# A change to a kernel

A Trainium2 kernel in Tile. Each change is traced through the code before it is run; then its result is given, and at the end why.

## The inputs

From the reference program:

~~~python
D_MODEL = 2048
BATCH = 1
SEQ = 256
DEPTH = 1
HEAD_DIM = 128
N_ATTN_HEADS = 8
ATTN_W = N_ATTN_HEADS * HEAD_DIM
DILATED_PATTERNS = ((128, 1), (512, 4), (2048, 16))
BAND_BLOCK = 128
N_GLA_HEADS = 4
GLA_DK = 128
GLA_DV = 256
GLA_KW = N_GLA_HEADS * GLA_DK
GLA_VW = N_GLA_HEADS * GLA_DV
GLA_GATE_RANK = 16
GLA_TAU = 16.0
GLA_CHUNK = 64
MIX_COLS = 3 * ATTN_W + 2 * GLA_KW + 2 * GLA_VW + GLA_GATE_RANK
N_MEM = 256
N_XATTN_HEADS = 4
XATTN_W = N_XATTN_HEADS * HEAD_DIM
D_FF = 5632
ROPE_THETA = 10000.0
EPS = 1e-6
NEG = -1e30
kernel_name = "hybrid_dilated_gla_macaron_layer"
_drawn_inputs = setup_inputs
def setup_inputs(seed: int = 0) -> dict:
    key = jax.random.key(seed)
    ks = iter(jax.random.split(key, 32))
    L = DEPTH
    def w(shape, fan_in):
        return jax.random.normal(next(ks), shape, jnp.float32) * (fan_in ** -0.5)
    def gain(shape):
        return 1.0 + 0.02 * jax.random.normal(next(ks), shape, jnp.float32)
    return {
        "x": jax.random.normal(next(ks), (BATCH, SEQ, D_MODEL), jnp.float32),
        "mem": jax.random.normal(next(ks), (BATCH, N_MEM, D_MODEL), jnp.float32),
        "ffn1_norm": gain((L, D_MODEL)),
        "ffn1_w_gate": w((L, D_MODEL, D_FF), D_MODEL),
        "ffn1_w_up": w((L, D_MODEL, D_FF), D_MODEL),
        "ffn1_w_down": w((L, D_FF, D_MODEL), D_FF),
        "mix_norm": gain((L, D_MODEL)),
        "w_in": w((L, D_MODEL, MIX_COLS), D_MODEL),
        "attn_q_norm": gain((L, HEAD_DIM)),
        "attn_k_norm": gain((L, HEAD_DIM)),
        "gla_w_gate2": w((L, GLA_GATE_RANK, GLA_KW), GLA_GATE_RANK),
        "gla_b_gate2": 0.01 * jax.random.normal(next(ks), (L, GLA_KW), jnp.float32),
        "gla_out_norm": gain((L, GLA_DV)),
        "w_out": w((L, ATTN_W + GLA_VW, D_MODEL), ATTN_W + GLA_VW),
        "xattn_norm": gain((L, D_MODEL)),
        "mem_norm": gain((L, D_MODEL)),
        "xattn_w_q": w((L, D_MODEL, XATTN_W), D_MODEL),
        "xattn_w_k": w((L, D_MODEL, XATTN_W), D_MODEL),
        "xattn_w_v": w((L, D_MODEL, XATTN_W), D_MODEL),
        "xattn_q_norm": gain((L, HEAD_DIM)),
        "xattn_k_norm": gain((L, HEAD_DIM)),
        "xattn_w_o": w((L, XATTN_W, D_MODEL), XATTN_W),
        "ffn2_norm": gain((L, D_MODEL)),
        "ffn2_w_gate": w((L, D_MODEL, D_FF), D_MODEL),
        "ffn2_w_up": w((L, D_MODEL, D_FF), D_MODEL),
        "ffn2_w_down": w((L, D_FF, D_MODEL), D_FF),
    }
def setup_inputs(seed=0):
    import zlib
    import numpy as np
    out = dict(_drawn_inputs(seed))
    spreads = {}
    factors = {'ffn1_norm': 5.372,
     'mix_norm': 3.38,
     'attn_q_norm': 8.0,
     'attn_k_norm': 8.0,
     'gla_b_gate2': 8.0,
     'gla_out_norm': 7.755,
     'xattn_norm': 8.0,
     'mem_norm': 8.0,
     'xattn_q_norm': 8.0,
     'xattn_k_norm': 8.0,
     'ffn2_norm': 7.815}
    for name, (base, spread) in spreads.items():
        noise = np.random.default_rng([zlib.crc32(name.encode()), seed]).standard_normal(out[name].shape)
        drawn = base * np.exp(spread * noise) if base else spread * noise
        out[name] = __import__('jax').numpy.asarray(drawn.astype(out[name].dtype))
    for name, factor in factors.items():
        out[name] = (out[name] * factor).astype(out[name].dtype)
    return out
~~~

## The kernel

This version passes the check below.

~~~python
from contextlib import ExitStack
import concourse.bass as bass
import concourse.tile as tile
from concourse import mybir
from concourse.masks import make_identity
from concourse._compat import with_exitstack
F32 = mybir.dt.float32
F32R = mybir.dt.float32r
U32 = mybir.dt.uint32
AF = mybir.ActivationFunctionType
ALU = mybir.AluOpType
AX = mybir.AxisListType
PSUM = bass.MemoryType.PSUM
P = 128
S = 256
TT = S // P
D = 2048
NC = D // 512
FF = 5632
NF = FF // 512
EPS = 1e-6
NEG = 1e30
HD = 128
CH = 64
WPRI = 200
WARM = 10
WB = 4
PR0 = 10
PR1 = 9
ATT = 4
XK = 7
MEML = 3
SCD = 1
SCI = 1
ROPE = 8
XPRI = 170
MEM0 = 2
MEMS = 3
UB = 34
SB = 6
FRAW = 3
FWB = 3
PARTS = ((0, 1, 2, 3), (4, 5, 6, 7), (8, 9, 10))
@with_exitstack
def layer_kernel(ctx: ExitStack, tc: tile.TileContext, A: dict, out: bass.AP):
    nc = tc.nc
    V, SC, G, PE, SY = nc.vector, nc.scalar, nc.gpsimd, nc.tensor, nc.sync
    con = ctx.enter_context(tc.tile_pool(name="con", bufs=1))
    wp = ctx.enter_context(tc.tile_pool(name="wp", bufs=3))
    sp = ctx.enter_context(tc.tile_pool(name="sp", bufs=SB))
    st = ctx.enter_context(tc.tile_pool(name="st", bufs=16))
    pa = ctx.enter_context(tc.tile_pool(name="pa", bufs=4, space=PSUM))
    pm = ctx.enter_context(tc.tile_pool(name="pm", bufs=4, space=PSUM))
    phase = {}
    def open_phase(name, half_step):
        phase.update(half_step=half_step, loads=0,
                     pool=tc.alloc_tile_pool(name=name, bufs=1, reuse_waits="tile"))
    def close_phase():
        phase["pool"].release()
    def U(shape, dt, name):
        return phase["pool"].tile(shape, dt, tag="u", name=name, bufs=UB)
    def FT(tag, bufs, shape, dt, name):
        return phase["pool"].tile(shape, dt, tag=tag, name=name, bufs=bufs)
    def W2(shape, name, dt=F32):
        return sp.tile(shape, dt, tag="w", name=name)
    def ST(n, name):
        return st.tile([P, n], F32, tag="st", name=name)
    def PM(shape, name):
        return pm.tile(shape, F32, tag="ps", name=name)
    pend = []
    def later(n, fn):
        pend.append([n, fn])
    def tick():
        due = []
        for e in pend:
            e[0] -= 1
            if e[0] <= 0:
                due.append(e)
        for e in due:
            pend.remove(e)
            e[1]()
    gain = con.tile([P, 82], F32, name="gain")
    xload, wload = [], []
    open_phase("half1", True)
    with tc.high_priority(100000):
        SY.dma_start(gain, A["gains"])
        for g in range(3):
            raw = wp.tile([P, 4, 512], F32, tag="raw", name="raw")
            wload.append(raw)
            step = 2 if g else 1
            xr = FT("h", 8, [P, 4, S], F32, "xr")
            xload.append(xr)
            for k in range(0, 4, step):
                SY.dma_start(xr[:, k:k + step], A["xT"][g, :, k:k + step])
                SY.dma_start(raw[:, k:k + step], A["ffn1_w_gate"][0, g, :, k:k + step])
    xs = [con.tile([P, TT, 512], F32, name=f"x{c}") for c in range(NC)]
    def load(W, c, g):
        if wload:
            return wload.pop(0)
        kn, n = W.shape[-2:]
        with tc.high_priority(WPRI):
            phase["loads"] += 1
            if phase["half_step"] and phase["loads"] % 2:
                raw = FT("raw", FRAW, [P, kn, n], F32, "raw")
            else:
                raw = wp.tile([P, kn, n], F32, tag="raw", name="raw")
            SY.dma_start(raw, W[c, g])
        return raw
    def split(wh, wl, src):
        SC.copy(wh, src)
        V.tensor_sub(wl, src, wh.bitcast(F32))
    def wgroup(W, c, g, fine=None):
        raw = load(W, c, g)
        n = W.shape[-1]
        kn = W.shape[-2]
        whole = phase["half_step"]
        m = kn if whole else kn // 2
        for h in range(1 if whole else 2):
            with tc.high_priority(WPRI):
                wh, wl = (FT(x, FWB if whole else WB, [P, m, n], F32R, x) for x in ("wh", "wl"))
                for i in range(m if fine else 1):
                    d = slice(i, i + 1) if fine else slice(0, m)
                    if fine:
                        fine(m * h + i)
                    split(wh[:, d], wl[:, d], raw[:, m * h + d.start:m * h + d.stop])
            ks = [(kn * g + m * h + kk, wh[:, kk], wl[:, kk]) for kk in range(m)]
            for i in range(0, m, kn // 2):
                yield ks[i:i + kn // 2]
    def mm3(acc, lhs, half, first, last, ts=range(TT), seeded=False):
        for t in ts:
            for i, (k, wh, wl) in enumerate(half):
                lh, ll = lhs(k, t)
                PE.matmul(acc[t], lh, wh, start=first and i == 0, stop=False, skip_group_check=seeded)
                PE.matmul(acc[t], lh, wl, start=False, stop=False, skip_group_check=seeded)
                PE.matmul(acc[t], ll, wh, start=False, stop=last and i == len(half) - 1, skip_group_check=seeded)
    def sums_of(ga, gb, put):
        (ah, al), (bh, bl) = ga, gb
        fa, fb = (FT("h", 8, [P, 4, S], F32, n) for n in ("fa", "fb"))
        V.tensor_add(fa, ah.bitcast(F32), al.bitcast(F32))
        V.tensor_add(fb, bh.bitcast(F32), bl.bitcast(F32))
        t0, t1 = slice(0, P), slice(P, S)
        sa, sb = (FT("h", 8, [P, 2, 4, P], F32, n) for n in ("sa", "sb"))
        V.tensor_sub(sa[:, 0], fa[:, :, t1], fb[:, :, t1])
        V.tensor_sub(sa[:, 1], sa[:, 0], fa[:, :, t0])
        V.tensor_sub(sb[:, 0], fa[:, :, t0], fa[:, :, t1])
        V.tensor_add(sb[:, 1], fb[:, :, t0], sa[:, 1])
        for i, x in enumerate((sa, sb)):
            split(*put(i), x)
    def product(acc, lhs, w, start):
        wh, wl = w
        first = start
        for i, j, w in ((0, 0, wh), (1, 0, wh), (0, 1, wl)):
            for k in range(4):
                PE.matmul(acc, lhs(k)[i], w[:, k], start=first, stop=j == 1 and k == 3, skip_group_check=not start)
                first = False
        tick()
    def strassen(Wl, cl, Wr, cr, lhs, ab, sums, groups):
        a, b = ab
        ral, rar = load(Wl, cl, a), load(Wr, cr, a)
        rbr, rbl = load(Wr, cr, b), load(Wl, cl, b)
        def parts(src):
            with tc.high_priority(WPRI):
                wh, wl = (FT(x, FWB, [P, 4, 512], F32R, x) for x in ("wh", "wl"))
                split(wh, wl, src)
            return wh, wl
        def add(dst, x, y):
            with tc.high_priority(WPRI):
                V.tensor_add(dst, x, y)
        def accumulate(dst, x):
            with tc.high_priority(WPRI):
                G.dma_start(dst, x, accum_op=ALU.add)
        def of(g, t):
            return lambda k: lhs(4 * g + k, t)
        def s_(i):
            return lambda k: tuple(x[:, i, k] for x in sums)
        x, y = PM([P, 512], "x"), PM([P, 512], "y")
        c0l, c0r, c1r = (pa.tile([P, 512], F32, tag="acc", name="acc") for _ in range(3))
        product(x, of(a, 0), parts(ral), True)
        with tc.high_priority(WPRI):
            SC.copy(c0l, x)
        add(ral, ral, rar)
        accumulate(rar, rbr)
        product(y, s_(0), parts(ral), True)
        with tc.high_priority(WPRI):
            ys = W2([P, 512], "ys")
            SC.copy(ys, y)
        add(ral, ral, rbr)
        product(x, s_(1), parts(ral), False)
        with tc.high_priority(WPRI):
            V.tensor_sub(c0r, ys, x)
        product(c0l, of(b, 0), parts(rbl), False)
        accumulate(ral, rbl)
        product(x, s_(2), parts(rar), False)
        with tc.high_priority(WPRI):
            V.tensor_sub(c1r, ys, x)
        product(c0r, s_(3), parts(rbr), False)
        accs = ((c0l, x), (c0r, c1r))
        for i, g in enumerate(groups):
            for acc, W, c in zip(accs, (Wl, Wr), (cl, cr)):
                for h, half in enumerate(wgroup(W, c, g)):
                    mm3(acc, lhs, half, False, i == len(groups) - 1 and h == 1, seeded=True)
                    tick()
                if i == 0 and W is Wl and c == cl:
                    product(x, of(b, 1), parts(ral), False)
        return accs
    def proj(W, c, lhs, groups, fine=None, last=False):
        n = W.shape[-1]
        acc = [pa.tile([P, n], F32, tag="acc", name="acc") for _ in range(TT)]
        groups = list(groups)
        for i, g in enumerate(groups):
            if fine and i:
                fine(4 * i)
            if last and i == len(groups) - 1:
                both = [w for half in wgroup(W, c, g) for w in half]
                for t in range(TT):
                    mm3(acc, lhs, both, i == 0, True, (t,))
                break
            for h, half in enumerate(wgroup(W, c, g, fine if i == 0 else None)):
                mm3(acc, lhs, half, i == 0 and h == 0, i == len(groups) - 1 and h == 1)
                tick()
        return acc
    def split_from_psum(hi, lo, ps):
        SC.copy(hi, ps)
        V.tensor_sub(lo, ps, hi.bitcast(F32))
    xT = {}
    def xtiles(c):
        hi = con.tile([P, 4, S], F32R, name=f"xTh{c}", tag=f"xTh{c}")
        lo = con.tile([P, 4, S], F32R, name=f"xTl{c}", tag=f"xTl{c}")
        xT[c] = (hi, lo)
        return hi, lo
    def packed_load(src, k0, n):
        xr = U([P, n, S], F32, "xr")
        SY.dma_start(xr, src[k0 // 4, :, k0 % 4:k0 % 4 + n])
        return xr
    def packed(xr, k0, n, hi, lo, g0):
        if n == 1:
            SC.activation(xr[:, 0], xr[:, 0], AF.Copy, scale=gain[:, g0 + k0:g0 + k0 + 1])
        else:
            G.tensor_tensor(xr, xr, gain[:, g0 + k0:g0 + k0 + n].unsqueeze(2).broadcast_to([P, n, S]), op=ALU.mult)
        SC.copy(hi, xr)
        V.tensor_sub(lo, xr, hi.bitcast(F32))
    def sumsq(c, src, ss):
        for t in range(TT):
            junk = W2([P, 512], "junk")
            SC.activation(junk, src[:, t], AF.Square, accum_out=ss[:, t, c:c + 1])
    def norm_chunk(c, src, g0, ss):
        sumsq(c, src, ss)
        def turn():
            hi, lo = xtiles(c)
            for t in range(TT):
                tp = PM([P, 4, P], "tp")
                for j in range(4):
                    PE.transpose(tp[:, j], src[:, t, j * P:(j + 1) * P], ident)
                xg = W2([P, 4, P], "xg")
                V.tensor_tensor(xg, tp, gain[:, g0 + 4 * c:g0 + 4 * c + 4].unsqueeze(2).broadcast_to([P, 4, P]),
                                op=ALU.mult)
                sl = slice(t * P, (t + 1) * P)
                SC.copy(hi[:, :, sl], xg)
                V.tensor_sub(lo[:, :, sl], xg, hi[:, :, sl].bitcast(F32))
        later(1, turn)
    def lhs_x(k, t):
        hi, lo = xT[k // 4]
        sl = slice(t * P, (t + 1) * P)
        return hi[:, k % 4, sl], lo[:, k % 4, sl]
    def rpow(dst, src):
        G.tensor_tensor(dst, src, mhalf[:, :src.shape[1]], op=ALU.pow)
    def rstd_of(ss, name):
        tot = ST(TT, name + "t")
        V.tensor_reduce(tot, ss, axis=AX.X, op=ALU.add)
        ms = ST(TT, name + "m")
        V.tensor_scalar(ms, tot, 1.0 / D, EPS, op0=ALU.mult, op1=ALU.add)
        r = con.tile([P, TT], F32, name=name)
        rpow(r, ms)
        return r
    def new_ss(name):
        return con.tile([P, TT, NC], F32, name=name)
    def ffn(pre, r, after, fine=None, last=False):
        wg, wu, wd = (A[f"{pre}_w_{n}"] for n in ("gate", "up", "down"))
        hT = {}
        def turn(f, hs):
            hi, lo = (FT("h", 8, [P, 4, S], F32R, n) for n in ("hTh", "hTl"))
            for t in range(TT):
                tp = PM([P, 4, P], "tp")
                for j in range(4):
                    PE.transpose(tp[:, j], hs[t][:, j * P:(j + 1) * P], ident)
                sl = slice(t * P, (t + 1) * P)
                split_from_psum(hi[:, :, sl], lo[:, :, sl], tp)
            hT[f] = (hi, lo)
        def lhs_h(k, t):
            sl = slice(t * P, (t + 1) * P)
            return tuple(p[:, k % 4, sl] for p in hT[k // 4])
        sums = None
        for part in PARTS:
            for f in part:
                if sums is None:
                    gate = proj(wg, f, lhs_x, range(4), fine)
                    if callable(r):
                        r = r()
                else:
                    gate, upv = strassen(wg, f, wu, f, lhs_x, (0, 1), sums, (2, 3))
                sg = []
                with tc.high_priority(WPRI):
                    for t in range(TT):
                        s = W2([P, 512], "sg")
                        SC.activation(s, gate[t], AF.Silu, scale=r[:, t:t + 1])
                        sg.append(s)
                if sums is None:
                    upv = proj(wu, f, lhs_x, range(4))
                hs = []
                with tc.high_priority(WPRI):
                    for t in range(TT):
                        h = W2([P, 512], "h")
                        V.scalar_tensor_tensor(h, upv[t], r[:, t:t + 1], sg[t], op0=ALU.mult, op1=ALU.mult)
                        hs.append(h)
                later(2, lambda f=f, hs=hs: turn(f, hs))
                if sums is None:
                    sums = tuple(FT(n, 1, [P, 4, 4, P], F32R, n) for n in ("sh", "sl"))
                    with tc.high_priority(WPRI):
                        sums_of(xT[0], xT[1], lambda i: tuple(p[:, 2 * i:2 * i + 2] for p in sums))
            end = part is PARTS[-1]
            for c in range(NC):
                acc = proj(wd, c, lhs_h, part, last=last and end and c == NC - 1)
                for t in range(TT):
                    V.scalar_tensor_tensor(xs[c][:, t], acc[t], 0.5, xs[c][:, t], op0=ALU.mult, op1=ALU.add)
                if end:
                    after(c)
    def head_scale(acc, r, r2, t, scale_in, sign, name):
        sq = W2([P, 4, HD], "sq")
        SC.activation(sq, acc.rearrange("p (h d) -> p h d", d=HD), AF.Square)
        ss = ST(4, name + "s")
        V.tensor_reduce(ss, sq, axis=AX.X, op=ALU.add)
        ms = ST(4, name + "m")
        a, b = (1.0, HD * EPS) if scale_in else (1.0 / HD, EPS)
        V.tensor_scalar(ms, ss, r2[:, t:t + 1], None, op0=ALU.mult)
        V.tensor_scalar(ms, ms, a, b, op0=ALU.mult, op1=ALU.add)
        rs = ST(4, name + "r")
        rpow(rs, ms)
        f = ST(4, name + "f")
        V.tensor_scalar(f, rs, r[:, t:t + 1], sign, op0=ALU.mult, op1=ALU.mult)
        return f
    def squared(r, name):
        r2 = con.tile([P, TT], F32, name=name)
        V.tensor_mul(r2, r, r)
        return r2
    mhalf = con.tile([P, P], F32, name="mhalf")
    V.memset(mhalf, -0.5)
    warm = ST(1, "warm")
    SC.activation(warm, mhalf[:, 0:1], AF.Silu)
    wps = PM([P, P], "wps")
    for i in range(WARM):
        PE.matmul(wps, mhalf, mhalf, start=True, stop=True)
    ident = con.tile([P, P], F32, name="ident")
    make_identity(nc, ident)
    def first(k):
        if k < 4:
            if k == 0:
                xtiles(0)
            hi, lo = xT[0]
            packed(xload[0][:, k:k + 1], k, 1, hi[:, k:k + 1], lo[:, k:k + 1], 0)
            if k == 3:
                xload.pop(0)
        else:
            with tc.high_priority(WPRI):
                hi, lo = xtiles(k // 4)
                if xload:
                    xr = xload.pop(0)
                else:
                    xr = FT("h", 8, [P, 4, S], F32, "xr")
                    SY.dma_start(xr, A["xT"][k // 4])
                for j in (0, 2):
                    packed(xr[:, j:j + 2], k + j, 2, hi[:, j:j + 2], lo[:, j:j + 2], 0)
    def load_x():
        ss1 = new_ss("ss1")
        for c in range(NC):
            with tc.high_priority(XPRI - 34 * c):
                SY.dma_start(xs[c], A["x"][0, :, c * 512:(c + 1) * 512].rearrange("(t p) d -> p t d", p=P))
            sumsq(c, xs[c], ss1)
        return rstd_of(ss1, "r1")
    ss2 = new_ss("ss2")
    ffn("ffn1", load_x, lambda c: norm_chunk(c, xs[c], 16, ss2), fine=first)
    r2 = rstd_of(ss2, "r2")
    close_phase()
    open_phase("middle", False)
    win = A["w_in"]
    r2sq = squared(r2, "r2sq")
    rq = con.tile([P, TT], F32, name="rq")
    V.tensor_scalar(rq, r2, float(HD) ** -0.5, None, op0=ALU.mult)
    graw = U([P, 16, 16], F32, "graw")
    SY.dma_start(graw, A["w_rank"])
    ghl = U([P, 16, 32], F32R, "ghl")
    SC.copy(ghl[:, :, 0:16], graw)
    V.tensor_sub(ghl[:, :, 16:32], graw, ghl[:, :, 0:16].bitcast(F32))
    wg2 = U([33, 512], F32, "wg2")
    SY.dma_start(wg2, A["w_rank2"])
    glrT = U([33, S], F32, "glrT")
    G.memset(glrT[32:33, :], 1.0)
    keep = U([P, P], F32, "keep")
    G.memset(keep, 1.0)
    G.memset(keep.rearrange("p (c j) -> p c j", j=CH)[:, :, 0:1], 0.0)
    hm = con.tile([P, 2], F32, name="hm")
    G.memset(hm, 0.0)
    G.memset(hm[0:CH, 0:1], 1.0)
    G.memset(hm[CH:P, 1:2], 1.0)
    cm = U([P, P], U32, "cm")
    SY.dma_start(cm, A["c_chunk"])
    gon = U([P, 256], F32, "gon")
    SY.dma_start(gon, A["gla_out_norm"][0].partition_broadcast(P))
    cnt = U([P, 384], F32, "cnt")
    SY.dma_start(cnt, A["c_count"])
    off = U([P, 384], F32, "off")
    SY.dma_start(off, A["c_mask"])
    def per_t(name):
        return [U([P, 4, P], F32, name) for _ in range(TT)]
    eb, enb, edec = per_t("eb"), per_t("enb"), per_t("edec")
    qeT, keT, kdT = per_t("qeT"), per_t("keT"), per_t("kdT")
    def gated(which, c):
        acc = proj(win, c, lhs_x, range(4))
        sc_ = []
        for t in range(TT):
            qs = U([P, 512], F32, "qs")
            SC.activation(qs, acc[t], AF.Copy, scale=(rq if which == "q" else r2)[:, t:t + 1])
            sc_.append(qs)
        def turn():
            for t in range(TT):
                tp = PM([P, 4, P], "tp")
                for j in range(4):
                    PE.transpose(tp[:, j], sc_[t][:, j * P:(j + 1) * P], ident)
                if which == "q":
                    V.tensor_mul(qeT[t], tp, eb[t])
                else:
                    V.tensor_mul(keT[t], tp, enb[t])
                    V.tensor_mul(kdT[t], tp, edec[t])
        return turn
    q_turn = gated("q", 6)
    r2b = con.tile([P, TT, 32], F32, name="r2b")
    V.tensor_copy(r2b, r2.unsqueeze(2).broadcast_to([P, TT, 32]))
    gps = PM([32, S], "gps")
    for k in range(16):
        hi, lo = xT[k // 4]
        PE.matmul(gps, ghl[:, k], hi[:, k % 4], start=(k == 0), stop=False)
        PE.matmul(gps, ghl[:, k], lo[:, k % 4], start=False, stop=(k == 15))
    rps = PM([32, S], "rps")
    for t in range(TT):
        PE.matmul(rps[:, t * P:(t + 1) * P], r2b[:, t], ident, start=True, stop=True)
    rrow = W2([32, S], "rrow")
    SC.copy(rrow, rps)
    V.tensor_mul(glrT[0:32, :], gps, rrow)
    def decays():
        zps, lzs = [], []
        for t in range(TT):
            zp = PM([P, 4, P], "zp")
            for h in range(4):
                PE.matmul(zp[:, h], wg2[:, h * P:(h + 1) * P], glrT[:, t * P:(t + 1) * P], start=True, stop=True)
            zps.append(zp)
        for t in range(TT):
            lz = U([P, 4, P], F32, "lz")
            SC.activation(lz, zps[t], AF.Abs)
            lzs.append(lz)
        for t in range(TT):
            SC.activation(lzs[t], lzs[t], AF.Exp, scale=-1.0)
        for t in range(TT):
            SC.activation(lzs[t], lzs[t], AF.Ln, bias=1.0)
        for t in range(TT):
            la = U([P, 4, P], F32, "la")
            V.scalar_tensor_tensor(la, zps[t], 0.0, lzs[t], op0=ALU.min, op1=ALU.subtract)
            cb = U([P, 4, P], F32, "cb")
            for h in range(4):
                V.tensor_tensor_scan(cb[:, h], keep, la[:, h], 0.0, op0=ALU.mult, op1=ALU.add)
            cb4 = cb.rearrange("p h (c j) -> p (h c) j", j=CH)
            bd = U([P, 8, CH], F32, "bd")
            V.tensor_tensor(bd, cb4[:, :, CH - 1:CH].broadcast_to([P, 8, CH]), cb4, op=ALU.subtract)
            SC.activation(eb[t], cb, AF.Exp, scale=1.0 / 16.0)
            SC.activation(enb[t], cb, AF.Exp, scale=-1.0 / 16.0)
            SC.activation(edec[t].rearrange("p h (c j) -> p (h c) j", j=CH), bd, AF.Exp, scale=1.0 / 16.0)
    later(1, decays)
    later(7, q_turn)
    k_turn = gated("k", 7)
    kd = []
    def kd_turn():
        for t in range(TT):
            tp = PM([P, 4, P], "tp")
            for j in range(4):
                PE.transpose(tp[:, j], kdT[t][:, j], ident)
            for c in range(2 if t == 0 else 1):
                k_ = U([P, 4, P], F32, "kd")
                SC.activation(k_, tp, AF.Copy, scale=hm[:, c:c + 1])
                kd.append(k_)
    at = per_t("at")
    for t in range(TT):
        G.memset(at[t], 0.0)
    def gated_scores():
        for t in range(TT):
            ap = PM([P, 4, P], "ap")
            for h in range(4):
                PE.matmul(ap[:, h], keT[t][:, h], qeT[t][:, h], start=True, stop=True)
            V.copy_predicated(at[t], cm.unsqueeze(1).broadcast_to([P, 4, P]), ap)
    later(1, k_turn)
    later(3, gated_scores)
    later(4, kd_turn)
    vg = [[U([P, 512], F32, "vg") for _ in range(TT)] for _ in range(2)]
    og = [[U([P, 512], F32, "og") for _ in range(TT)] for _ in range(2)]
    sts = {}
    orr = {}
    def states(p2):
        for c in range(3):
            t, j = c // 2, c % 2
            dsp = PM([P, 2, 256], "dsp")
            for hh in range(2):
                PE.matmul(dsp[:, hh], kd[c][:, 2 * p2 + hh], vg[p2][t][:, hh * 256:hh * 256 + 256], start=True, stop=True)
            sh = U([P, 2, 256], F32, "sh")
            if c == 0:
                SC.copy(sh, dsp)
            else:
                for hh in range(2):
                    V.scalar_tensor_tensor(sh[:, hh], sts[p2, c - 1][:, hh],
                                           eb[t][:, 2 * p2 + hh, j * CH + CH - 1:j * CH + CH], dsp[:, hh],
                                           op0=ALU.mult, op1=ALU.add)
            sts[p2, c] = sh
    def outputs(p2):
        oss = ST(4, "oss")
        for t in range(TT):
            op = PM([P, 2, 256], "op")
            for hh in range(2):
                h = 2 * p2 + hh
                PE.matmul(op[:, hh], at[t][:, h], vg[p2][t][:, hh * 256:hh * 256 + 256], start=True, stop=True)
                for c in (2 * t, 2 * t + 1):
                    if c:
                        rows = slice((c % 2) * CH, (c % 2) * CH + CH)
                        PE.matmul(op[rows, hh], qeT[t][:, h, rows], sts[p2, c - 1][:, hh], start=False,
                                  stop=False, skip_group_check=True)
            SC.copy(og[p2][t], op.rearrange("p a b -> p (a b)"))
            for hh in range(2):
                junk = W2([P, 256], "junk")
                SC.activation(junk, og[p2][t][:, hh * 256:hh * 256 + 256], AF.Square,
                              accum_out=oss[:, 2 * t + hh:2 * t + hh + 1])
        om = ST(4, "om")
        V.tensor_scalar(om, oss, 1.0 / 256, EPS, op0=ALU.mult, op1=ALU.add)
        rr = con.tile([P, 4], F32, name=f"orr{p2}")
        rpow(rr, om)
        orr[p2] = rr
    for p2 in range(2):
        acc = proj(win, 8 + p2, lhs_x, range(4))
        for t in range(TT):
            SC.activation(vg[p2][t], acc[t], AF.Copy, scale=r2[:, t:t + 1])
        later(1, lambda p2=p2: states(p2))
        later(3, lambda p2=p2: outputs(p2))
    mT = {}
    def gate_turn(p2, o2s):
        for t in range(TT):
            hi = U([P, 4, P], F32R, "mTh")
            lo = U([P, 4, P], F32R, "mTl")
            tp = PM([P, 4, P], "tp")
            for j in range(4):
                PE.transpose(tp[:, j], o2s[t][:, j * P:(j + 1) * P], ident)
            split_from_psum(hi, lo, tp)
            mT[2 + p2, t] = (hi, lo)
    for p2 in range(2):
        acc = proj(win, 10 + p2, lhs_x, range(4))
        o2s = []
        for t in range(TT):
            sr = W2([P, 2, 256], "sr")
            SC.activation(sr, acc[t].rearrange("p (a b) -> p a b", b=256), AF.Silu, scale=r2[:, t:t + 1])
            gs_ = W2([P, 2, 256], "gsr")
            G.tensor_tensor(gs_, sr, gon.unsqueeze(1).broadcast_to([P, 2, 256]), op=ALU.mult)
            o2 = U([P, 512], F32, "o2")
            for hh in range(2):
                vs = slice(hh * 256, hh * 256 + 256)
                V.scalar_tensor_tensor(o2[:, vs], og[p2][t][:, vs], orr[p2][:, 2 * t + hh:2 * t + hh + 1], gs_[:, hh],
                                       op0=ALU.mult, op1=ALU.mult)
            o2s.append(o2)
        later(2, lambda p2=p2, o2s=o2s: gate_turn(p2, o2s))
    gb = W2([P, 4, HD], "gb")
    SY.dma_start(gb.rearrange("p a d -> p (a d)"), A["rope_gains"].partition_broadcast(P))
    tab = per_t("tab")
    for t in range(TT):
        SY.dma_start(tab[t], A["c_rope"][t * P:(t + 1) * P])
        G.tensor_tensor(tab[t], tab[t], gb, op=ALU.mult)
    T = {}
    pn = {}
    def roped(which, g, i, c):
        acc = proj(win, c, lhs_x, range(4))
        qns = []
        for t in range(TT):
            f = head_scale(acc[t], r2, r2sq, t, which == "q", 1.0, which)
            un = W2([P, 4, 2, 64], "un")
            for h in range(4):
                SC.activation(un[:, h].rearrange("p s d -> p (s d)"), acc[t][:, h * HD:(h + 1) * HD], AF.Copy,
                              scale=f[:, h:h + 1])
            a_ = tab[t][:, 2 * i].unsqueeze(1).broadcast_to([P, 4, HD])
            t1 = W2([P, 4, HD], "t1")
            G.tensor_tensor(t1, un.rearrange("p h s d -> p h (s d)"), a_, op=ALU.mult)
            t2 = W2([P, 4, 2, 64], "t2")
            for s in range(2):
                b_ = tab[t][:, 2 * i + 1, 64 * s:64 * s + 64].unsqueeze(1).broadcast_to([P, 4, 64])
                V.tensor_tensor(t2[:, :, s], un[:, :, 1 - s], b_, op=ALU.mult)
            qn = U([P, 4, HD], F32, "qn")
            V.tensor_add(qn, t1, t2.rearrange("p h s d -> p h (s d)"))
            qns.append(qn)
        def turn():
            for h0 in (0, 2):
                tp = PM([P, 2, TT, P], "tp")
                for j in range(2):
                    for t in range(TT):
                        PE.transpose(tp[:, j, t], qns[t][:, h0 + j], ident)
                dst = U([P, 2, S], F32, which + "T")
                SC.copy(dst, tp.rearrange("p a t d -> p a (t d)"))
                T[which, g, h0] = dst
        later(ROPE, turn)
    def scores(g, h0):
        qT, kT = T["q", g, h0], T["k", g, h0]
        for j in range(2):
            h = h0 + j
            sc = PM([P, 384], "sc")
            PE.matmul(sc[:, 0:128], qT[:, j, 0:128], kT[:, j, 0:128], start=True, stop=True)
            PE.matmul(sc[:, 128:384], qT[:, j, 128:256], kT[:, j, :], start=True, stop=True)
            s_ = W2([P, 384], "s_")
            mn = ST(2, "mn")
            den = ST(2, "den")
            p_ = W2([P, 384], "p_")
            pc = U([P, 384], F32, "pc")
            for t, sl in ((0, slice(0, 128)), (1, slice(128, 384))):
                V.tensor_tensor_reduce(s_[:, sl], sc[:, sl], off[:, sl], 1.0, 3e38, ALU.add, ALU.min, mn[:, t:t + 1])
                SC.activation(p_[:, sl], s_[:, sl], AF.Exp, bias=mn[:, t:t + 1], scale=-1.0)
                V.scalar_tensor_tensor(pc[:, sl], p_[:, sl], 1.0, cnt[:, sl], op0=ALU.mult, op1=ALU.mult,
                                       accum_out=den[:, t:t + 1])
            rd = ST(2, "rd")
            V.reciprocal(rd, den)
            for t, sl in ((0, slice(0, 128)), (1, slice(128, 384))):
                SC.activation(pc[:, sl], pc[:, sl], AF.Copy, scale=rd[:, t:t + 1])
            pn[g, h] = pc
    def probs_turn(g):
        for h in range(4):
            tp = PM([P, 3, P], "tp")
            for j in range(3):
                PE.transpose(tp[:, j], pn[g, h][:, j * P:(j + 1) * P], ident)
            pT = U([P, 3, P], F32, "pT")
            SC.copy(pT, tp)
            pn[g, h] = pT
    def attend(g, va):
        for h0 in (0, 2):
            hi = U([P, 2, S], F32R, "mTh")
            lo = U([P, 2, S], F32R, "mTl")
            op = PM([P, 2, S], "op")
            for j in range(2):
                h = h0 + j
                hs = slice(h * HD, (h + 1) * HD)
                PE.matmul(op[:, j], va[0][:, hs], pn[g, h][:, 0:2].rearrange("p a b -> p (a b)"), start=True, stop=False)
                PE.matmul(op[:, j, 128:256], va[1][:, hs], pn[g, h][:, 2], start=False, stop=True)
            split_from_psum(hi, lo, op)
            mT[g, "h", h0] = (hi, lo)
    def values(g):
        acc = proj(win, 4 + g, lhs_x, range(4))
        va = []
        for t in range(TT):
            v_ = U([P, 512], F32, "va")
            SC.activation(v_, acc[t], AF.Copy, scale=r2[:, t:t + 1])
            va.append(v_)
        later(ATT, lambda: attend(g, va))
    def lhs_m(k, t):
        g = k // 4
        if g >= 2:
            return tuple(p[:, k % 4] for p in mT[g, t])
        return tuple(p[:, k % 2, t * P:(t + 1) * P] for p in mT[g, "h", k % 4 // 2 * 2])
    roped("q", 0, 0, 0)
    roped("k", 0, 1, 2)
    later(ROPE + SCD, lambda: scores(0, 0))
    later(ROPE + SCD + SCI, lambda: scores(0, 2))
    roped("q", 1, 0, 1)
    later(PR0, lambda: probs_turn(0))
    roped("k", 1, 1, 3)
    later(ROPE + SCD, lambda: scores(1, 0))
    later(ROPE + SCD + SCI, lambda: scores(1, 2))
    ssm = new_ss("ssm")
    mm = {}
    def mem_chunk(c):
        xrs = [packed_load(A["memT"], 4 * c + j, 2) for j in (0, 2)]
        def split():
            for j in (0, 2):
                hi = U([P, 2, S], F32R, "memh")
                lo = U([P, 2, S], F32R, "meml")
                packed(xrs[j // 2], 4 * c + j, 2, hi, lo, 48)
                mm[2 * c + j // 2] = (hi, lo)
        later(MEML, split)
    def mem_sq(c):
        for t in range(TT):
            mr = U([P, 512], F32, "mr")
            SY.dma_start(mr, A["mem"][0, t * P:(t + 1) * P, c * 512:(c + 1) * 512])
            junk = W2([P, 512], "junk")
            SC.activation(junk, mr, AF.Square, accum_out=ssm[:, t, c:c + 1])
    def lhs_mem(k, t):
        return tuple(p[:, k % 2, t * P:(t + 1) * P] for p in mm[k // 2])
    for c in range(NC):
        later(MEM0 + MEMS * c, lambda c=c: mem_chunk(c))
    values(0)
    later(PR1, lambda: probs_turn(1))
    values(1)
    for c in range(NC):
        later(1 + c, lambda c=c: mem_sq(c))
    def heads_T(acc, r, rsq, which, gcol, n):
        uns = []
        for t in range(TT):
            f = head_scale(acc[t], r, rsq, t, which == "q", -1.0 if which == "q" else 1.0, "x" + which)
            un = U([P, 4, HD], F32, "un")
            for h in range(4):
                SC.activation(un[:, h], acc[t][:, h * HD:(h + 1) * HD], AF.Copy, scale=f[:, h:h + 1])
            uns.append(un)
        def turn():
            for h0 in (0, 2):
                tp = PM([P, 2, TT, P], "tp")
                for j in range(2):
                    for t in range(TT):
                        PE.transpose(tp[:, j, t], uns[t][:, h0 + j], ident)
                dst = U([P, 2, S], F32, which + "T")
                SC.activation(dst, tp.rearrange("p a t d -> p a (t d)"), AF.Copy, scale=gain[:, gcol:gcol + 1])
                T["x" + which, h0] = dst
        later(n, turn)
    acc = proj(A["xattn_w_k"], 0, lhs_mem, range(4))
    rm = rstd_of(ssm, "rm")
    rmsq = squared(rm, "rmsq")
    heads_T(acc, rm, rmsq, "k", 81, XK)
    ss3 = new_ss("ss3")
    for c in range(NC):
        acc = proj(A["w_out"], c, lhs_m, (2, 3, 0, 1))
        for t in range(TT):
            V.tensor_add(xs[c][:, t], acc[t], xs[c][:, t])
        norm_chunk(c, xs[c], 32, ss3)
    r3 = rstd_of(ss3, "r3")
    r3sq = squared(r3, "r3sq")
    acc = proj(A["xattn_w_q"], 0, lhs_x, range(4))
    heads_T(acc, r3, r3sq, "q", 80, 3)
    xp = {}
    def xscores(h0):
        for h in (h0, h0 + 1):
            sc = PM([P, TT, S], "sc")
            for t in range(TT):
                PE.matmul(sc[:, t], T["xq", h0][:, h - h0, t * P:(t + 1) * P], T["xk", h0][:, h - h0], start=True, stop=True)
            mn = ST(2, "mn")
            V.tensor_reduce(mn, sc, axis=AX.X, op=ALU.min)
            den = ST(2, "den")
            p_ = U([P, TT, S], F32, "p_")
            for t in range(TT):
                SC.activation(p_[:, t], sc[:, t], AF.Exp, bias=mn[:, t:t + 1], scale=-1.0, accum_out=den[:, t:t + 1])
            rd = ST(2, "rd")
            V.reciprocal(rd, den)
            for t in range(TT):
                V.tensor_scalar(p_[:, t], p_[:, t], rd[:, t:t + 1], None, op0=ALU.mult)
            xp[h] = p_
    def xprobs_turn(h0):
        for h in (h0, h0 + 1):
            tp = PM([P, 2, TT, P], "tp")
            for t in range(TT):
                for j in range(2):
                    PE.transpose(tp[:, j, t], xp[h][:, t, j * P:(j + 1) * P], ident)
            pT = U([P, 2, S], F32, "pT")
            SC.copy(pT, tp.rearrange("p a b c -> p a (b c)"))
            xp[h] = pT
    later(4, lambda: xscores(0))
    later(5, lambda: xscores(2))
    later(6, lambda: xprobs_turn(0))
    later(7, lambda: xprobs_turn(2))
    ox = {}
    def xattend(h0, vm):
        hi = U([P, 2, S], F32R, "oh")
        lo = U([P, 2, S], F32R, "ol")
        op = PM([P, 2, S], "op")
        for a in range(2):
            for j in range(2):
                PE.matmul(op[:, a], vm[:, j, a * HD:(a + 1) * HD], xp[h0 + a][:, j], start=(j == 0), stop=(j == 1))
        split_from_psum(hi, lo, op)
        ox[h0 // 2] = (hi, lo)
    def lhs_o(k, t):
        return tuple(p[:, k % 2, t * P:(t + 1) * P] for p in ox[k // 2])
    for hv in range(2):
        acc = proj(A["xattn_w_v"], hv, lhs_mem, range(2))
        vm = U([P, TT, 256], F32, "vm")
        for t in range(TT):
            SC.activation(vm[:, t], acc[t], AF.Copy, scale=rm[:, t:t + 1])
        later(3 if hv == 0 else 1, lambda hv=hv, vm=vm: xattend(2 * hv, vm))
    ss4 = new_ss("ss4")
    wo = A["xattn_w_o"]
    for c in range(0, NC, 2):
        pair = (c, c + 1)
        acc = {d: [pa.tile([P, 512], F32, tag="acc", name="acc") for _ in range(TT)] for d in pair}
        gens = {d: wgroup(wo, d, 0) for d in pair}
        for h in range(2):
            for d in pair:
                mm3(acc[d], lhs_o, next(gens[d]), h == 0, h == 1)
                tick()
        for d in pair:
            for t in range(TT):
                V.tensor_add(xs[d][:, t], acc[d][t], xs[d][:, t])
            norm_chunk(d, xs[d], 64, ss4)
    r4 = rstd_of(ss4, "r4")
    close_phase()
    def store(c):
        for t in range(TT):
            SC.dma_start(out[0, t * P:(t + 1) * P, c * 512:(c + 1) * 512], xs[c][:, t])
    open_phase("half2", True)
    ffn("ffn2", r4, store, last=True)
    close_phase()
    assert not pend
def _pack(w, n=512):
    import numpy as np
    w = np.asarray(w)
    kn = 2048 // n
    K, N = w.shape
    return np.ascontiguousarray(w.reshape(K // (P * kn), kn, P, N // n, n).transpose(3, 0, 2, 1, 4))
def _columns(x):
    import numpy as np
    return np.ascontiguousarray(np.asarray(x).T.reshape(NC, 4, P, S).transpose(0, 2, 1, 3))
def _layouts(a):
    import numpy as np
    a = {k: np.asarray(v) for k, v in a.items()}
    r = {"x": a["x"], "mem": a["mem"], "xT": _columns(a["x"][0]), "memT": _columns(a["mem"][0])}
    for n in ("ffn1_w_gate", "ffn1_w_up", "ffn1_w_down", "w_out", "xattn_w_q", "xattn_w_k", "xattn_w_o",
              "ffn2_w_gate", "ffn2_w_up", "ffn2_w_down"):
        r[n] = _pack(a[n][0])
    r["xattn_w_v"] = _pack(a["xattn_w_v"][0], 256)
    r["w_in"] = _pack(a["w_in"][0][:, :6144])
    r["w_rank"] = np.ascontiguousarray(a["w_in"][0][:, 6144:].reshape(16, P, 16).transpose(1, 0, 2))
    r["w_rank2"] = np.concatenate([a["gla_w_gate2"][0], a["gla_w_gate2"][0], a["gla_b_gate2"]], axis=0)
    cols = [a[n][0].reshape(16, P).T for n in ("ffn1_norm", "mix_norm", "xattn_norm", "mem_norm", "ffn2_norm")]
    cols += [a[n].T for n in ("xattn_q_norm", "xattn_k_norm")]
    r["gains"] = np.ascontiguousarray(np.concatenate(cols, axis=1))
    r["gla_out_norm"] = a["gla_out_norm"]
    g = []
    for n in ("attn_q_norm", "attn_k_norm"):
        v = a[n][0]
        g += [v, v[64:], v[:64]]
    r["rope_gains"] = np.concatenate(g)
    return r
def _constants():
    import numpy as np
    half = HD // 2
    inv = np.float32(10000.0) ** (-np.arange(half, dtype=np.float32) / np.float32(half))
    ang = np.arange(S, dtype=np.float32)[:, None] * inv.astype(np.float32)[None, :]
    cos, sin = np.cos(ang), np.sin(ang)
    a, b = np.concatenate([cos, cos], 1), np.concatenate([-sin, sin], 1)
    rope = np.stack([-a, -b, a, b], axis=1).astype(np.float32)
    i, j = np.arange(S)[:, None], np.arange(S)[None, :]
    cnt = np.zeros((S, S), np.float32)
    for w, r in ((128, 1), (512, 4), (2048, 16)):
        cnt += (j <= i) & ((i - j) % r == 0) & ((i - j) // r <= w // r)
    cnt = np.concatenate([cnt[:P, :P], cnt[P:]], axis=1)
    mask = np.where(cnt > 0, 0.0, NEG).astype(np.float32)
    k, q = np.arange(P)[:, None], np.arange(P)[None, :]
    chunk = ((k <= q) & (k // CH == q // CH)).astype(np.uint32)
    return {"c_rope": rope, "c_count": cnt, "c_mask": mask, "c_chunk": chunk}
def kernel(**inputs):
    import numpy as _np
    import concourse.bacc as _bacc
    import concourse.tile as _tile
    from concourse import mybir as _mybir
    from concourse.bass_utils import run_bass_kernel_spmd as _run
    nc = _bacc.Bacc("TRN2", target_bir_lowering=False, num_devices=1)
    arrays, args = {}, {}
    for name, a in list(_layouts(inputs).items()) + list(_constants().items()):
        a = _np.ascontiguousarray(a)
        arrays[f"in_{name}_dram"] = a
        args[name] = nc.dram_tensor(f"in_{name}_dram", a.shape, _mybir.dt.from_np(a.dtype), kind="ExternalInput").ap()
    out = nc.dram_tensor("out_0_dram", (1, S, D), F32, kind="ExternalOutput").ap()
    with _tile.TileContext(nc) as tc:
        layer_kernel(tc, args, out)
    r = _run(nc, [arrays], core_ids=[0])
    return r.results[0]["out_0_dram"]
~~~

## The check

Each version is built for the chip and then run in the instruction-level simulator with its race detector on. The run must end, and the outputs must be finite and agree with the reference within bounds. A version can fail by a data race, a semaphore race, a deadlock, NaN or inf, wrong values, a read of memory that it has not written, or a refusal by the build. The simulator fills memory that was never written with NaN and refuses most reads of bytes that still belong to an earlier tile. Tile gives a tile its slot at its first write; tiles of one tag take their slots in the order in which the code first writes them, while other ready work may be reordered; a deadlock over slots is found when the kernel is built. The race detector takes semaphore waits and drains, with what follows from them, as order. Queue order serves between TensorE's matmuls and transposes, except in the row-tile case below; on another engine it does not order a compute instruction's write after an earlier compute instruction's read, whatever the distance. It also counts as data races, when nothing orders them, two engines on one PSUM bank and 32-partition quadrant, reads included; two matmuls from different row tiles of one tiling mode into one bank and quadrant; and two Pool instructions in which different Q7 cores both read or both write the same 16 partitions, the cores being counted from each operand's start partition. A wait on an engine's compute instruction covers its earlier compute instructions. Most reads of SBUF or PSUM bytes last written under another tensor's name are refused, padding included.

## Change 1, to the kernel above

~~~diff
--- before.py
+++ after.py
@@ -24,7 +24,6 @@
 CH = 64
 WPRI = 200
 WARM = 10
-WB = 4
 PR0 = 10
 PR1 = 9
 ATT = 4
@@ -36,7 +35,7 @@
 XPRI = 170
 MEM0 = 2
 MEMS = 3
-UB = 34
+UB = 36
 SB = 6
 FRAW = 3
 FWB = 3
@@ -47,6 +46,7 @@
     V, SC, G, PE, SY = nc.vector, nc.scalar, nc.gpsimd, nc.tensor, nc.sync
     con = ctx.enter_context(tc.tile_pool(name="con", bufs=1))
     wp = ctx.enter_context(tc.tile_pool(name="wp", bufs=3))
+    ws = ctx.enter_context(tc.tile_pool(name="ws", bufs=FWB))
     sp = ctx.enter_context(tc.tile_pool(name="sp", bufs=SB))
     st = ctx.enter_context(tc.tile_pool(name="st", bufs=16))
     pa = ctx.enter_context(tc.tile_pool(name="pa", bufs=4, space=PSUM))
@@ -109,23 +109,22 @@
     def split(wh, wl, src):
         SC.copy(wh, src)
         V.tensor_sub(wl, src, wh.bitcast(F32))
+    def split_tiles(kn, n):
+        return tuple(ws.tile([P, kn, n], F32R, tag=x, name=x) for x in ("wh", "wl"))
     def wgroup(W, c, g, fine=None):
         raw = load(W, c, g)
         n = W.shape[-1]
         kn = W.shape[-2]
-        whole = phase["half_step"]
-        m = kn if whole else kn // 2
-        for h in range(1 if whole else 2):
-            with tc.high_priority(WPRI):
-                wh, wl = (FT(x, FWB if whole else WB, [P, m, n], F32R, x) for x in ("wh", "wl"))
-                for i in range(m if fine else 1):
-                    d = slice(i, i + 1) if fine else slice(0, m)
-                    if fine:
-                        fine(m * h + i)
-                    split(wh[:, d], wl[:, d], raw[:, m * h + d.start:m * h + d.stop])
-            ks = [(kn * g + m * h + kk, wh[:, kk], wl[:, kk]) for kk in range(m)]
-            for i in range(0, m, kn // 2):
-                yield ks[i:i + kn // 2]
+        with tc.high_priority(WPRI):
+            wh, wl = split_tiles(kn, n)
+            for i in range(kn if fine else 1):
+                d = slice(i, i + 1) if fine else slice(0, kn)
+                if fine:
+                    fine(i)
+                split(wh[:, d], wl[:, d], raw[:, d])
+        ks = [(kn * g + kk, wh[:, kk], wl[:, kk]) for kk in range(kn)]
+        yield ks[:kn // 2]
+        yield ks[kn // 2:]
     def mm3(acc, lhs, half, first, last, ts=range(TT), seeded=False):
         for t in ts:
             for i, (k, wh, wl) in enumerate(half):
@@ -160,7 +159,7 @@
         rbr, rbl = load(Wr, cr, b), load(Wl, cl, b)
         def parts(src):
             with tc.high_priority(WPRI):
-                wh, wl = (FT(x, FWB, [P, 4, 512], F32R, x) for x in ("wh", "wl"))
+                wh, wl = split_tiles(4, 512)
                 split(wh, wl, src)
             return wh, wl
         def add(dst, x, y):
@@ -305,6 +304,8 @@
                         SC.activation(s, gate[t], AF.Silu, scale=r[:, t:t + 1])
                         sg.append(s)
                 if sums is None:
+                    sums = tuple(FT(n, 1, [P, 4, 4, P], F32R, n) for n in ("sh", "sl"))
+                    sums_of(xT[0], xT[1], lambda i: tuple(p[:, 2 * i:2 * i + 2] for p in sums))
                     upv = proj(wu, f, lhs_x, range(4))
                 hs = []
                 with tc.high_priority(WPRI):
@@ -313,10 +314,6 @@
                         V.scalar_tensor_tensor(h, upv[t], r[:, t:t + 1], sg[t], op0=ALU.mult, op1=ALU.mult)
                         hs.append(h)
                 later(2, lambda f=f, hs=hs: turn(f, hs))
-                if sums is None:
-                    sums = tuple(FT(n, 1, [P, 4, 4, P], F32R, n) for n in ("sh", "sl"))
-                    with tc.high_priority(WPRI):
-                        sums_of(xT[0], xT[1], lambda i: tuple(p[:, 2 * i:2 * i + 2] for p in sums))
             end = part is PARTS[-1]
             for c in range(NC):
                 acc = proj(wd, c, lhs_h, part, last=last and end and c == NC - 1)
~~~

### Trace

1. The hunks in order.
 - `WB = 4` is deleted.
 - `UB` goes from 34 to 36, so tag `u` of the middle phase has 36 slots.
 - A pool `ws` with `bufs=FWB` (3) is opened after `wp` and lives to the end.
 - `split_tiles` is new: tags `wh` and `wl` in `ws`, shape `[P, kn, n]`, F32R.
 - `wgroup` splits a whole group into one tile pair in every phase and yields two halves.
 - `parts` in `strassen` takes its pair from `split_tiles(4, 512)`.
 - The `sums` block (tags `sh`, `sl`, four `h` tiles) moves before `upv = proj(wu, ...)` and loses `high_priority(WPRI)`.

2. Names. `WB` was read only in the old `wgroup` line `FWB if whole else WB`, which is gone. `whole`, `m` and the inner `h` of `wgroup` have no reader left. `FWB` and `P` are module names. No local is called `ws` elsewhere. The inner `split()` of `mem_chunk` is local to it, so the `split` called by `wgroup` and `parts` remains the outer one. Closed.

3. Space, per partition.
 - `con`: `x0..x3` 4 x 4096 = 16384, `xTh`/`xTl` 8 x 4096 = 32768, `gain` 328 padded to 352, `mhalf` 512, `ident` 512, `r2b` 256, and 17 small tiles of at most 32 (five `ss`, five `r`, `r2sq`, `rmsq`, `r3sq`, `rq`, `hm`, two `orr`) = 544. Sum 51328.
 - `wp` 3 x 8192 = 24576, `sp` 6 x 2048 = 12288, `st` 16 x 32 = 512.
 - `ws`: two tags x 3 x 8192 = 49152.
 - Half phase: `h` 8 x 4096 = 32768, `raw` 3 x 8192 = 24576, `sh` and `sl` 2 x 8192 = 16384, together 73728.
 - Middle phase: 36 x 2048 = 73728.
 Total in every phase: 51328 + 24576 + 12288 + 512 + 49152 + 73728 = 211584. The Trainium skill's SBUF page gives 224 KiB less a 16 KiB descriptor scratch, 208 KiB = 212992. The margin is about 1,200 bytes.
 The half phases before the change held 32768 + 24576 + 49152 + 16384 = 122880 in the phase pool; now 49152 + 73728 = 122880. The peak does not move, and the middle phase rises to exactly that peak. Closed by arithmetic.

4. Is any `ws` tile larger than 8192 bytes? `_pack` gives kn = 2048 / n: n = 512 has kn = 4, n = 256 (`xattn_w_v`) has kn = 8. Both give kn x n x 4 = 8192. Closed.

5. Indices in `wgroup`. For kn = 4, g = 0: k = 0, 1 then 2, 3; g = 2: 8, 9 then 10, 11; g = 3: 12, 13 then 14, 15. For `xattn_w_v`, g = 1: k = 8..11 then 12..15, the same sequence as the old m = 4 halves. `kk` indexes `wh[:, kk]` over the full tile, and the split covers `slice(0, kn)` of `raw`, so every byte read by a matmul is written. With `fine`, d runs over 0:1, 1:2, 2:3, 3:4 and `fine(i)` gets 0..3, which equals the old `m * h + i` at h = 0. The generator gives two halves, so `h == 1` still marks `stop`, and the tick count per group remains two. Every `later` delay falls at the same place, and `assert not pend` is not disturbed.

6. Can three whole slots in the middle deadlock, where there were four half slots? In `proj` one pair is in use at a time in code order: group 0 is written, its two halves are consumed, then group 1 is written. In the `xattn_w_o` loop, `next(gens[d])` runs d = 0, d = 1, then d = 0, d = 1 again: pair A is written and half read, pair B is written and half read, then the second halves. Two pairs are live, three slots exist. The next loop trip (c = 2) writes a third pair into the free slot and a fourth that waits for A's last matmul. That matmul needs `lhs_o`, produced earlier in code. In the first loop trip the ticks run `xattend` and possibly older closures, none of which write `wh` or `wl`. No wait points backward. The suspended generators hold only Python objects; after the second yield they emit nothing. Closed.

7. `ox[1]` must exist at the first `lhs_o` of k = 2. It is made by `later(1, ...)` after hv = 1. The first tick in the loop comes after `mm3` for d = 0, h = 0, which reads k = 0, 1 (`ox[0]`). k = 2, 3 are read only at h = 1, after two ticks. Step 5 showed the tick sequence and k sequence to be the old ones, so the whole-group split changes nothing for `ox`.

8. `ws` across phases. Weights of the middle now reuse slots that last held half1 weights. A slot of tag `wh` is released after its last matmul or `tensor_sub`, and Tile orders the next write after that. The first `wh` of the middle is fully written by `SC.copy` before `V.tensor_sub` reads it, and both are written before the matmuls. No read crosses to another tile's name. The race question at the old phase boundary disappears for these tags.

9. `strassen` products. Each `parts(...)` pair is consumed by the `product` directly after it. The w_up and w_gate groups that follow use the same tags in code order. Live count is one, slots three. The in-place `add(ral, ral, rar)` and the accumulating DMA are untouched; a DMA into `rar` follows the reads by dependence. Closed.

10. The moved sums: are `xT[0]` and `xT[1]` written by then? In ffn1, `proj(wg, ..., fine)` calls `first(0..3)` for group 0 and `first(4)`, `first(8)`, `first(12)` after, so all four exist. In ffn2, the pending turns from `norm_chunk(2)` and `norm_chunk(3)` fire at the first tick of the gate projection. `xT[0]` and `xT[1]` were turned in the second pair's first tick of `xattn_w_o`. The sums read the current tiles. Does a tick in `proj(wu)` replace them before ffn1's strassen? Nothing is pending there in ffn1, and `norm_chunk` comes only in the last part. Closed.

11. Slots of `h` in ffn1: four `xr` (three preloaded, one in `first(12)`), then `fa`, `fb`, `sa`, `sb` fill eight. `hTh` of f = 0 takes the first `xr` slot, whose readers were in `first`. The order of first writes, `xr` then sums then `turn`, is the old one, since `turn` was deferred by two ticks. The four tiles of part 0 use all eight slots; the later ones wait for `sb`'s split on SC and V, which depends only on `xT` and `fa`/`fb`. No cycle.

12. Does lower priority break anything? Priority alters when the sums are issued, while `product(y, s_(0), ...)` still depends on `sh` and `sl` by tracked writes. `s_(3)` reads slot index 3, written by the second `put(1)` through `p[:, 2:4]`. High-priority splits may overtake the sums until the three `wh` slots are full; those are freed by the `wu` matmuls, which need no sums. Strassen's `s_(0)` product waits for sums whose inputs are long ready. Closed.

13. `if sums is None` is tested twice in a trip. The second block after the gate now sets `sums` before `proj(wu)` within the same branch, and the removed third test has no remaining user. `upv` is assigned in that branch on f = 0 and by `strassen` otherwise. Closed.

14. Engines and memories. The new operands are SBUF F32R tiles written by SC and V and read by PE, at legal shapes of up to [P, 8, 256]. PSUM tags are unchanged, so no bank pairing changes.

15. Weighing. No fault was found. The riskiest points are the margin of about 1,200 bytes, closed by `UB = 36` giving exactly the old peak, and the two live pairs in the `xattn_w_o` loop, closed by `bufs=FWB` being 3. The arithmetic of the outputs is the same as before. The forecast is a pass.

Verdict before the run: it passes the check (chance of passing: 92 in 100).

### Result

The version passed the check. It also gave the right result on a Trainium2 chip.

## Why change 1 passed

A near version deadlocked:

~~~text
DeadlockException: Deadlock detected!
Tile meml_6974 (needed by I-6977, InstTensorTensor from kernel.py::241) is waiting for a slot of tag 'u' of pool 'middle' (bufs=24); all of that tag's slots are held by cnt_4734, mTh_5759, mTh_5768, mTh_5937, mTh_5946, mTl_5760, mTl_5769, mTl_5938, mTl_5947, memh_6890, memh_6895, memh_6968, memh_6973, meml_6891, meml_6896, meml_6969, off_4736, pT_6810, pT_6816, pT_6822, pT_6828, xr_6888, xr_6964, xr_6966.
Tile acc_7238 (needed by I-7246, InstMatmult from kernel.py::133) is waiting for a slot of tag 'acc' (without tag= or offset=, a tile's tag is its name) of pool 'pa' (bufs=4); all of that tag's slots are held by acc_6770, acc_6771, acc_6982, acc_6983.
[cut]
~~~

From that version to this one (the hunks that bear on the fault; 4 others are left out):

~~~diff
--- before.py
+++ after.py
@@ -37,5 +36,5 @@
 MEM0 = 2
 MEMS = 3
-UB = 24
+UB = 36
 SB = 6
 FRAW = 3
@@ -48,4 +47,5 @@
     con = ctx.enter_context(tc.tile_pool(name="con", bufs=1))
     wp = ctx.enter_context(tc.tile_pool(name="wp", bufs=3))
+    ws = ctx.enter_context(tc.tile_pool(name="ws", bufs=FWB))
     sp = ctx.enter_context(tc.tile_pool(name="sp", bufs=SB))
     st = ctx.enter_context(tc.tile_pool(name="st", bufs=16))
@@ -110,21 +110,20 @@
         SC.copy(wh, src)
         V.tensor_sub(wl, src, wh.bitcast(F32))
+    def split_tiles(kn, n):
+        return tuple(ws.tile([P, kn, n], F32R, tag=x, name=x) for x in ("wh", "wl"))
     def wgroup(W, c, g, fine=None):
         raw = load(W, c, g)
         n = W.shape[-1]
         kn = W.shape[-2]
-        whole = phase["half_step"]
-        m = kn if whole else kn // 2
-        for h in range(1 if whole else 2):
-            with tc.high_priority(WPRI):
-                wh, wl = (FT(x, FWB if whole else WB, [P, m, n], F32R, x) for x in ("wh", "wl"))
-                for i in range(m if fine else 1):
-                    d = slice(i, i + 1) if fine else slice(0, m)
-                    if fine:
-                        fine(m * h + i)
-                    split(wh[:, d], wl[:, d], raw[:, m * h + d.start:m * h + d.stop])
-            ks = [(kn * g + m * h + kk, wh[:, kk], wl[:, kk]) for kk in range(m)]
-            for i in range(0, m, kn // 2):
-                yield ks[i:i + kn // 2]
+        with tc.high_priority(WPRI):
+            wh, wl = split_tiles(kn, n)
+            for i in range(kn if fine else 1):
+                d = slice(i, i + 1) if fine else slice(0, kn)
+                if fine:
+                    fine(i)
+                split(wh[:, d], wl[:, d], raw[:, d])
+        ks = [(kn * g + kk, wh[:, kk], wl[:, kk]) for kk in range(kn)]
+        yield ks[:kn // 2]
+        yield ks[kn // 2:]
     def mm3(acc, lhs, half, first, last, ts=range(TT), seeded=False):
         for t in ts:
~~~

The place that could break most easily is tag `u` of the middle phase. `UB = 36` keeps it right; the kernel before change 1 had 34, and the change adds no `u` tile.

The near version differs here by `UB = 24`. The message says that `meml_6974` waits while 24 tiles hold every slot. They are 8 `mTh`/`mTl`, 4 `memh`, 3 `meml`, 4 `pT`, 3 `xr`, `cnt` and `off`.

By the rule given with the task, tiles of one tag are first written in code order. Likely `acc_6770` and `acc_6771` are the accumulators of `values(0)`. Their copy writes `va`, a `u` tile that comes after `meml_6974` in code. The four `pT` are freed only by `attend(0)`, which reads `va`. The `memh` and `meml` tiles wait for the `xattn_w_k` and `xattn_w_v` projections, `cnt` and `off` for `scores(1, ...)`, and the `mT` tiles for `w_out`. All of these come later. The undrained accumulators then leave `acc_7238` without a slot.

The other changes hold too. The middle phase reaches 36 x 2048 = 73728 bytes, equal to the half phases outside `ws`. The `xattn_w_o` loop keeps two `wh`/`wl` pairs half read, and `bufs=FWB` gives three.

The trace in hindsight. The forecast was right. Steps 3 and 6 decided it: 211584 bytes against about 208 KiB, and two live pairs against three slots; both recount correctly. The trace never counted live `u` tiles or tested their order, the hazard the near version shows. It gave only the change from 34 to 36 and its space.

Step 11 is false in "The four tiles of part 0 use all eight slots": `PARTS[0]` has four values of f, each with `hTh` and `hTl`, so eight tiles.

The pass settles that the build accepts the space and finds no slot cycle after the sums moved and lost their priority. The chip's right result is a separate run.

To carry over. When a change to a Tile kernel moves buffers between pools and resets a shared tag's `bufs`, add up the bytes and also count the tiles of that tag alive at its fullest point. Where these fill every slot, check that some holder's last reader needs no tile of the tag first written later in code.
